# Residual stream held in a three-deep SBUF ring between pipeline legs, instead of a round trip through DRAM; gather rings shortened to pay for it

A Trainium2 kernel in raw Bass, reviewed for correctness before it was run.

## The reference

~~~python
import math
import jax, jax.numpy as jnp
from jax import lax
import numpy as np
D_MODEL = 1024
BATCH = 1
SEQ = 512
DEPTH = 2
CHUNK = 64
RMS_EPS = 1e-6
SSM_GROUP = 16
SSM_WIDTH = D_MODEL // 4
SSM_GROUPS = SSM_WIDTH // SSM_GROUP
SSM_STATE = 64
GMLP_HEADS = 4
GMLP_HEAD_DIM = 64
GMLP_WIDTH = GMLP_HEADS * GMLP_HEAD_DIM
GMLP_BLOCK = 128
ATT_HEADS = 8
ATT_HEAD_DIM = 64
ATT_WIDTH = ATT_HEADS * ATT_HEAD_DIM
KV_RANK = 128
IDX_HEADS = 4
IDX_DIM = 64
TOPK_MAX = 256
Q_BLOCK = 128
MIX_WIDTH = SSM_WIDTH + GMLP_WIDTH + ATT_WIDTH
IN_SIZES = (SSM_WIDTH, GMLP_WIDTH, GMLP_WIDTH, ATT_WIDTH, KV_RANK, IDX_HEADS * IDX_DIM, IDX_DIM, IDX_HEADS)
IN_WIDTH = sum(IN_SIZES)
IN_SPLITS = [sum(IN_SIZES[:i + 1]) for i in range(len(IN_SIZES) - 1)]
PEER_HEADS = 8
PEER_KEY_DIM = 128
PEER_N_KEYS = 128
PEER_N_EXPERTS = PEER_N_KEYS * PEER_N_KEYS
PEER_TOPK = 16
PEER_TOKEN_BLOCK = 128
kernel_name = "hybrid_s5_gmlp_dsa_peer_adaln"
def rms_norm(x, g):
    xf = x.astype(jnp.float32)
    y = xf * lax.rsqrt(jnp.mean(xf * xf, axis=-1, keepdims=True) + RMS_EPS)
    return (y * g.astype(jnp.float32)).astype(x.dtype)
def ssm_mixer(u, a_re_log, a_im, b_re, b_im, c_re, c_im, d_skip, log_dt, w_glu, b_glu):
    f32 = jnp.float32
    Bsz, L, _ = u.shape
    uf = u.astype(f32)
    ug = uf.reshape(Bsz, L, SSM_GROUPS, SSM_GROUP)
    lam_re = -jnp.exp(a_re_log.astype(f32))
    lam_im = a_im.astype(f32)
    dt = jnp.exp(log_dt.astype(f32))[:, None]
    mag = jnp.exp(lam_re * dt)
    abar_re = mag * jnp.cos(lam_im * dt)
    abar_im = mag * jnp.sin(lam_im * dt)
    den = lam_re * lam_re + lam_im * lam_im
    p = abar_re - 1.0
    q = abar_im
    f_re = (p * lam_re + q * lam_im) / den
    f_im = (q * lam_re - p * lam_im) / den
    br = b_re.astype(f32)
    bi = b_im.astype(f32)
    bb_re = f_re[..., None] * br - f_im[..., None] * bi
    bb_im = f_re[..., None] * bi + f_im[..., None] * br
    bu_re = jnp.einsum('gph,blgh->blgp', bb_re, ug)
    bu_im = jnp.einsum('gph,blgh->blgp', bb_im, ug)
    a_re_t = jnp.broadcast_to(abar_re, bu_re.shape)
    a_im_t = jnp.broadcast_to(abar_im, bu_re.shape)
    def combine(left, right):
        a1r, a1i, b1r, b1i = left
        a2r, a2i, b2r, b2i = right
        return (a1r * a2r - a1i * a2i,
                a1r * a2i + a1i * a2r,
                a2r * b1r - a2i * b1i + b2r,
                a2r * b1i + a2i * b1r + b2i)
    _, _, s_re, s_im = lax.associative_scan(combine, (a_re_t, a_im_t, bu_re, bu_im), axis=1)
    y = (jnp.einsum('ghp,blgp->blgh', c_re.astype(f32), s_re)
         - jnp.einsum('ghp,blgp->blgh', c_im.astype(f32), s_im))
    y = y.reshape(Bsz, L, SSM_WIDTH) + d_skip.astype(f32) * uf
    yg = jax.nn.gelu(y)
    out = yg * jax.nn.sigmoid(yg @ w_glu.astype(f32) + b_glu.astype(f32))
    return out.astype(u.dtype)
def gmlp_mixer(u, v, w_sp, b_sp):
    Bsz, L, _ = u.shape
    nb = L // GMLP_BLOCK
    vf = v.reshape(Bsz, nb, GMLP_BLOCK, GMLP_HEADS, GMLP_HEAD_DIM).astype(jnp.float32)
    mu = jnp.mean(vf, axis=-1, keepdims=True)
    var = jnp.mean(jnp.square(vf - mu), axis=-1, keepdims=True)
    vn = ((vf - mu) * lax.rsqrt(var + RMS_EPS)).astype(v.dtype)
    chunk_id = jnp.arange(GMLP_BLOCK) // CHUNK
    mask = chunk_id[:, None] >= chunk_id[None, :]
    w = jnp.where(mask[None], w_sp, 0.0)
    mixed = jnp.einsum('hts,bnshd->bnthd', w, vn) + b_sp.T[None, None, :, :, None]
    out = u.reshape(Bsz, nb, GMLP_BLOCK, GMLP_HEADS, GMLP_HEAD_DIM) * mixed
    return out.reshape(Bsz, L, GMLP_WIDTH)
def dsa_mixer(q, c_kv, q_idx, k_idx, w_idx, w_uk, w_uv):
    f32 = jnp.float32
    Bsz, L = q.shape[0], q.shape[1]
    topk = min(TOPK_MAX, L // 4)
    nqb = L // Q_BLOCK
    slopes = jnp.exp2(-8.0 * (jnp.arange(ATT_HEADS, dtype=f32) + 1.0) / ATT_HEADS)
    q_abs = jnp.einsum('blhd,hdr->blhr', q, w_uk) * (ATT_HEAD_DIM ** -0.5)
    w_scaled = w_idx * (IDX_HEADS ** -0.5)
    key_chunk = jnp.arange(L) // CHUNK
    b_ix = jnp.arange(Bsz)[:, None, None]
    def to_blocks(a):
        return jnp.moveaxis(a.reshape((Bsz, nqb, Q_BLOCK) + a.shape[2:]), 1, 0)
    def block_fn(args):
        qa, qi, wi, qpos = args
        s = jnp.einsum('bthd,bsd->bths', qi, k_idx) * (IDX_DIM ** -0.5)
        score = jnp.einsum('bth,bths->bts', wi, jax.nn.relu(s)).astype(f32)
        adm = key_chunk[None, :] <= (qpos // CHUNK)[:, None]
        score = jnp.where(adm[None], score, -jnp.inf)
        sel_score, sel = lax.top_k(score, topk)
        valid = jnp.isfinite(sel_score)
        kv = c_kv[b_ix, sel]
        logits = jnp.einsum('bthr,btkr->bthk', qa, kv).astype(f32)
        dist = jnp.abs(qpos[None, :, None] - sel).astype(f32)
        logits = logits - slopes[None, None, :, None] * dist[:, :, None, :]
        logits = jnp.where(valid[:, :, None, :], logits, -jnp.inf)
        probs = jax.nn.softmax(logits, axis=-1).astype(kv.dtype)
        return jnp.einsum('bthk,btkr->bthr', probs, kv)
    qpos_blocks = jnp.arange(L).reshape(nqb, Q_BLOCK)
    o = lax.map(block_fn, (to_blocks(q_abs), to_blocks(q_idx), to_blocks(w_scaled), qpos_blocks))
    o = jnp.moveaxis(o, 0, 1).reshape(Bsz, L, ATT_HEADS, KV_RANK)
    out = jnp.einsum('blhr,hrd->blhd', o, w_uv)
    return out.reshape(Bsz, L, ATT_WIDTH)
def peer_ffn(h, w_q, sub_k1, sub_k2, peer_u, peer_v):
    f32 = jnp.float32
    Bsz, L, D = h.shape
    half = PEER_KEY_DIM // 2
    q = (h @ w_q).reshape(Bsz, L, PEER_HEADS, 2, half)
    s1 = jnp.einsum('blhd,nd->blhn', q[..., 0, :], sub_k1).astype(f32)
    s2 = jnp.einsum('blhd,nd->blhn', q[..., 1, :], sub_k2).astype(f32)
    v1, i1 = lax.top_k(s1, PEER_TOPK)
    v2, i2 = lax.top_k(s2, PEER_TOPK)
    ncand = PEER_TOPK * PEER_TOPK
    cand = (v1[..., :, None] + v2[..., None, :]).reshape(Bsz, L, PEER_HEADS, ncand)
    cand_idx = (i1[..., :, None] * PEER_N_KEYS + i2[..., None, :]).reshape(Bsz, L, PEER_HEADS, ncand)
    top_s, pos = lax.top_k(cand, PEER_TOPK)
    experts = jnp.take_along_axis(cand_idx, pos, axis=-1)
    gates = jax.nn.softmax(top_s, axis=-1).astype(h.dtype)
    n_tok = Bsz * L
    nb = n_tok // PEER_TOKEN_BLOCK
    hk = PEER_HEADS * PEER_TOPK
    hb = h.reshape(nb, PEER_TOKEN_BLOCK, D)
    eb = experts.reshape(nb, PEER_TOKEN_BLOCK, hk)
    gb = gates.reshape(nb, PEER_TOKEN_BLOCK, hk)
    def block_fn(args):
        hx, e, g = args
        act = jax.nn.gelu(jnp.einsum('tkd,td->tk', peer_u[e], hx))
        return jnp.einsum('tk,tkd->td', g * act, peer_v[e])
    out = lax.map(block_fn, (hb, eb, gb))
    return out.reshape(Bsz, L, D)
def setup_inputs(seed: int = 0) -> dict:
    key = jax.random.key(seed)
    ks = iter(jax.random.split(key, 40))
    D = D_MODEL
    NL = DEPTH
    def nrm(shape, scale):
        return jax.random.normal(next(ks), shape, jnp.float32) * scale
    x = nrm((BATCH, SEQ, D), 1.0)
    c = nrm((BATCH, D), 1.0)
    norm1_g = 1.0 + nrm((NL, D), 0.02)
    norm2_g = 1.0 + nrm((NL, D), 0.02)
    w_mod = nrm((NL, D, 6 * D), 0.5 * D ** -0.5)
    b_mod = nrm((NL, 6 * D), 0.02)
    w_in = nrm((NL, D, IN_WIDTH), D ** -0.5)
    ssm_a_re_log = math.log(0.5) + nrm((NL, SSM_GROUPS, SSM_STATE), 0.01)
    ssm_a_im = math.pi * jnp.arange(SSM_STATE, dtype=jnp.float32)[None, None, :] + nrm((NL, SSM_GROUPS, SSM_STATE), 0.01)
    ssm_b_re = nrm((NL, SSM_GROUPS, SSM_STATE, SSM_GROUP), (2 * SSM_GROUP) ** -0.5)
    ssm_b_im = nrm((NL, SSM_GROUPS, SSM_STATE, SSM_GROUP), (2 * SSM_GROUP) ** -0.5)
    ssm_c_re = nrm((NL, SSM_GROUPS, SSM_GROUP, SSM_STATE), 2.0 * SSM_STATE ** -0.5)
    ssm_c_im = nrm((NL, SSM_GROUPS, SSM_GROUP, SSM_STATE), 2.0 * SSM_STATE ** -0.5)
    ssm_d = nrm((NL, SSM_WIDTH), 0.5)
    ssm_log_dt = jax.random.uniform(next(ks), (NL, SSM_GROUPS), jnp.float32, math.log(1e-3), math.log(1e-1))
    ssm_w_glu = nrm((NL, SSM_WIDTH, SSM_WIDTH), SSM_WIDTH ** -0.5)
    ssm_b_glu = nrm((NL, SSM_WIDTH), 0.02)
    gmlp_w_sp = nrm((NL, GMLP_HEADS, GMLP_BLOCK, GMLP_BLOCK), 0.05)
    gmlp_b_sp = 1.0 + nrm((NL, GMLP_HEADS, GMLP_BLOCK), 0.02)
    kv_norm_g = 1.0 + nrm((NL, KV_RANK), 0.02)
    w_uk = nrm((NL, ATT_HEADS, ATT_HEAD_DIM, KV_RANK), KV_RANK ** -0.5)
    w_uv = nrm((NL, ATT_HEADS, KV_RANK, ATT_HEAD_DIM), KV_RANK ** -0.5)
    w_out = nrm((NL, MIX_WIDTH, D), MIX_WIDTH ** -0.5)
    peer_w_q = nrm((NL, D, PEER_HEADS * PEER_KEY_DIM), D ** -0.5)
    peer_k1 = nrm((NL, PEER_N_KEYS, PEER_KEY_DIM // 2), (PEER_KEY_DIM // 2) ** -0.5)
    peer_k2 = nrm((NL, PEER_N_KEYS, PEER_KEY_DIM // 2), (PEER_KEY_DIM // 2) ** -0.5)
    peer_u = nrm((NL, PEER_N_EXPERTS, D), D ** -0.5)
    peer_v = nrm((NL, PEER_N_EXPERTS, D), 0.3)
    final_g = 1.0 + nrm((D,), 0.02)
    return {"x": x, "c": c, "norm1_g": norm1_g, "norm2_g": norm2_g, "w_mod": w_mod, "b_mod": b_mod,
            "w_in": w_in, "ssm_a_re_log": ssm_a_re_log, "ssm_a_im": ssm_a_im, "ssm_b_re": ssm_b_re,
            "ssm_b_im": ssm_b_im, "ssm_c_re": ssm_c_re, "ssm_c_im": ssm_c_im, "ssm_d": ssm_d,
            "ssm_log_dt": ssm_log_dt, "ssm_w_glu": ssm_w_glu, "ssm_b_glu": ssm_b_glu,
            "gmlp_w_sp": gmlp_w_sp, "gmlp_b_sp": gmlp_b_sp, "kv_norm_g": kv_norm_g, "w_uk": w_uk,
            "w_uv": w_uv, "w_out": w_out, "peer_w_q": peer_w_q, "peer_k1": peer_k1, "peer_k2": peer_k2,
            "peer_u": peer_u, "peer_v": peer_v, "final_g": final_g}
def reference(x, c, norm1_g, norm2_g, w_mod, b_mod, w_in, ssm_a_re_log, ssm_a_im, ssm_b_re, ssm_b_im,
              ssm_c_re, ssm_c_im, ssm_d, ssm_log_dt, ssm_w_glu, ssm_b_glu, gmlp_w_sp, gmlp_b_sp,
              kv_norm_g, w_uk, w_uv, w_out, peer_w_q, peer_k1, peer_k2, peer_u, peer_v, final_g):
    Bsz, L, _ = x.shape
    c_act = jax.nn.silu(c)
    for l in range(DEPTH):
        mod = c_act @ w_mod[l] + b_mod[l]
        sh1, sc1, g1, sh2, sc2, g2 = jnp.split(mod[:, None, :], 6, axis=-1)
        h = rms_norm(x, norm1_g[l]) * (1.0 + sc1) + sh1
        proj = h @ w_in[l]
        u_a, u_b, v_b, q, ckv, qi, ki, wi = jnp.split(proj, IN_SPLITS, axis=-1)
        y_a = ssm_mixer(u_a, ssm_a_re_log[l], ssm_a_im[l], ssm_b_re[l], ssm_b_im[l], ssm_c_re[l],
                        ssm_c_im[l], ssm_d[l], ssm_log_dt[l], ssm_w_glu[l], ssm_b_glu[l])
        y_b = gmlp_mixer(u_b, v_b, gmlp_w_sp[l], gmlp_b_sp[l])
        y_c = dsa_mixer(q.reshape(Bsz, L, ATT_HEADS, ATT_HEAD_DIM), rms_norm(ckv, kv_norm_g[l]),
                        qi.reshape(Bsz, L, IDX_HEADS, IDX_DIM), ki, wi, w_uk[l], w_uv[l])
        mix = jnp.concatenate([y_a, y_b, y_c], axis=-1)
        x = x + g1 * (mix @ w_out[l])
        h = rms_norm(x, norm2_g[l]) * (1.0 + sc2) + sh2
        x = x + g2 * peer_ffn(h, peer_w_q[l], peer_k1[l], peer_k2[l], peer_u[l], peer_v[l])
    return rms_norm(x, final_g)
_drawn_inputs = setup_inputs
def setup_inputs(seed=0):
    import zlib
    import numpy as np
    out = dict(_drawn_inputs(seed))
    spreads = {}
    factors = {'norm2_g': 4.541,
     'ssm_a_re_log': 64.0,
     'ssm_a_im': 3.188,
     'ssm_b_re': 3.951,
     'ssm_b_im': 4.426,
     'ssm_c_re': 11.869,
     'ssm_c_im': 10.66,
     'ssm_log_dt': 3.597,
     'ssm_w_glu': 5.136,
     'ssm_b_glu': 24.69,
     'gmlp_b_sp': 7.116,
     'kv_norm_g': 7.329,
     'final_g': 19.527}
    for name, (base, spread) in spreads.items():
        noise = np.random.default_rng([zlib.crc32(name.encode()), seed]).standard_normal(out[name].shape)
        drawn = base * np.exp(spread * noise) if base else spread * noise
        out[name] = __import__('jax').numpy.asarray(drawn.astype(out[name].dtype))
    for name, factor in factors.items():
        out[name] = (out[name] * factor).astype(out[name].dtype)
    return out
~~~

## The kernel before

This version passed the check below.

Parts that the change does not touch are left out, as marked.

~~~python
import math
from contextlib import ExitStack
import numpy as np
import concourse.bass as bass
from concourse import mybir
F32 = mybir.dt.float32
BF16 = mybir.dt.bfloat16
I32 = mybir.dt.int32
U32 = mybir.dt.uint32
ALU = mybir.AluOpType
ACT = mybir.ActivationFunctionType
AXX = mybir.AxisListType.X
D = 1024
T = 128
SEQ = 512
NB = SEQ // T
DEPTH = 2
KT = D // 128
EPS = 1e-6
IN_W = 1732
AH, AHD, RANK = 8, 64, 128
IH = 4
TOPK = 128
PH, PK, NKEY = 8, 16, 128
HK = PH * PK
NEXP = NKEY * NKEY
PAR_W, RAW_W = 2820, 288
NC = 4 * 16 + 12 * 4
NU, NV = 11, 11
NSTEP = T // 4
HS, HE = NSTEP // 2, HK // 2
NWM = 4
WML = 31 + 33 * 16
MOD_EARLY = 4
NEG = -1e30
GONE = -3e38
SLOPES = [2.0 ** (-8.0 * (h + 1) / AH) for h in range(AH)]
GELU_A, GELU_S = 0.044715, math.sqrt(2.0 / math.pi)
C_V, C_Q, C_CKV, C_QI, C_KI, C_WI = 512, 768, 1280, 1408, 1664, 1728
GROUPS = [(0, 512), (512, 512), (1024, 512), (1536, IN_W - 1536)]
SHIFT1, SCALE1, GATE1, SHIFT2, SCALE2, GATE2 = range(6)
DOTS = {"start": 5, "projected": [0, 14, 18, 21], "states": 30, "gated": 34, "scored": 38,
        "picked": [38 + (r + 1) * 10 // 16 for r in range(16)], "heads": [48 + (h + 1) * 26 // 8 for h in range(8)],
        "values": 82, "x1": 83, "queries": 95, "routing": [101, 107, 113, 117, 120, 122, 124]}
DOTS_FIRST = {"prepared": [1, 2, 5, 9, 12, 16, 20, 24, 28, 31], "start": 14, "projected": [0, 36, 40, 44],
# ... lines 46 to 48 left out
MIX = {"start": 1, "projected": [2, 3, 4, 5], "states": 6, "gated": 7, "picked": 11,
       "heads": [12, 13, 14, 15, 16, 16, 16, 18], "values": 19, "x1": 20, "h2": 21, "queries": [22, 23], "routing": 28}
MIX_FIRST = dict(MIX, mod=[0, 1, 1, 2, 9, 10, 11, 11, 12, 13, 14, 14], start=3, projected=[4, 6, 7, 8], states=10, gated=12,
# ... lines 52 to 56 left out
def seen(b):
    return (b + 1) * T
def dots_by(b, stage, i=None):
    n = (DOTS_FIRST if is_first(b) else DOTS)[stage]
    return n if i is None else n[i]
def mix_by(b, stage, i=None):
    n = (MIX_FIRST if is_first(b) else MIX)[stage]
    return n if i is None else n[i]
NAMES = """x_in idx_moved bsp_in ss1 h_ready hT_ps hT_sb proj_ps proj_sb ki_cached bu_ps bu_used prods y_ps glu_in glu_th
yg_ready z_ps z_th vn_ready ckvn_ready g_ps mix_ready ckvT_ps ckv_cached sc_ps relu_sb qa_ps qa_sb
lg_ps nmax exp_done p_ready pt_ps pt_sb o_ps o_sb yc_ps yc_sb out_ps x1_ready ss2 h2_ready
h2T_ps h2T_sb pq_ps pq_sb s_ps top_ready gexp routed chain act_pre act_th w_ready wT_ps wT_sb wm_ready dots
mixed xn_ready x1_loaded x1_saved cc_exp crep_ready e_ready e_ps mod_ps mod_sb gained b_loaded b2_loaded g2_saved g2_in hh_ps hh_sb params par_in part_ps part_sb bb_in w_l0 w_l1
gain_in state_re xo_ready x_out""".split()
def build(nc, A, out):
    ctx = ExitStack()
    with ctx:
        def sb(name, cols, dt=F32, rows=128):
            return ctx.enter_context(nc.sbuf_tensor(name, [rows, cols], dt))
        def ps(name, cols):
            return ctx.enter_context(nc.psum_tensor(name, [128, cols], F32))
        ringU = [sb(f"ringU{i}", D) for i in range(NU)]
        ringV = [sb(f"ringV{i}", D) for i in range(NV)]
        wm = [sb(f"wm{i}", WML) for i in range(2)]
        wring = [sb(f"wring{i}", KT * 512) for i in range(2)]
        gate1 = sb("gate1", D)
        mcol = sb("mcol", 32)
        wk = sb("wk", 4 * D)
        xs, hh, hT = sb("xs", D), sb("hh", D), sb("hT", D)
        mixT = sb("mixT", D)
        pr = sb("pr", 3 * 512 + 260)
        g2g = sb("g2g", D)
        cosT, sinT = sb("cosT", D), sb("sinT", D)
        BBre, BBim = sb("BBre", 256), sb("BBim", 256)
        nCre, crep = sb("nCre", 256), sb("crep", KT * 32)
        par = sb("par", PAR_W)
        wglu, wuk, wuv, wsT = (par[:, i * 512:(i + 1) * 512] for i in range(4))
        kT, kvg, CCre, nCim = par[:, 2048:2176], par[:, 2176:2304], par[:, 2304:2560], par[:, 2560:2816]
        dsk, bgh = par[:, 2816:2818], par[:, 2818:2820]
        bsp = mixT[0:1, 512:1024]
        ckv_all, ckvT_all, kiT_all = sb("ckv_all", 512), sb("ckvT_all", 512), sb("kiT_all", 512)
# ... lines 98 to 110 left out
        sm = wk[:, 3584:3584 + 40 * 8]
        raw, c_in = wk[:, 0:RAW_W], wk[:, 280:288]
        iota16, iotaH = sb("iota16", 16), sb("iotaH", 16 * PH, BF16)
        cols = sb("cols", 64)
        it = sb("it", 16, I32)
        state = sb("state", 16)
        py = ps("py", D)
        pj = [ps("pj0", 512), ps("pj1", 512)]
        pw = ps("pw", 2 * 512)
        h2p = ps("h2p", D)
        x_mid = nc.dram_tensor("x_mid", [SEQ, D], F32, kind="Internal").ap()
        g2_row = nc.dram_tensor("g2_row", [1, D], F32, kind="Internal").ap()
        x_mix = nc.dram_tensor("x_mix", [SEQ, D], F32, kind="Internal").ap()
        ux = A["peer_u"].rearrange("l e d -> (l e) d")
        vx = A["peer_v"].rearrange("l e d -> (l e) d")
        def col(i, n=1):
            return cols[:, i:i + n]
        def mod_col(i, k, n=1):
            at = {SHIFT1: 0, SCALE1: 8, SHIFT2: 16, SCALE2: 24}[i] + k
            return mcol[:, at:at + n]
        def mod_place(n):
            i, half = divmod(n, 2)
            if i in (GATE1, GATE2):
                return (gate1 if i == GATE1 else hh)[:, half * 512:(half + 1) * 512], 512
            return mod_col(i, 4 * half, 4), 4
# ... lines 136 to 140 left out
        S = {n: ctx.enter_context(nc.semaphore(n)) for n in NAMES}
        nums = sorted(s.num for s in S.values())
        assert nums == list(range(nums[0], nums[0] + len(nums)))
        arrive = ctx.enter_context(nc.semaphore("arrive"))
        go = {e: ctx.enter_context(nc.semaphore("go_" + e)) for e in ("pool", "act", "pe", "dve")}
        landU = [ctx.enter_context(nc.semaphore(f"landU{i}")) for i in range(NU)]
        landV = [ctx.enter_context(nc.semaphore(f"landV{i}")) for i in range(NV)]
        consts = ctx.enter_context(nc.semaphore("consts"))
# ... lines 149 to 173 left out
        def parameter_loads(eng, l):
            eng.dma_start(par[:, :], A["par"][l]).then_inc(S["par_in"], 16)
        block = ctx.enter_context(nc.Block())
        @block.gpsimd
        def _(pool):
# ... lines 179 to 191 left out
            for p in range(0, 128, 32):
                pool.wait_ge(consts, 11 + p // 32)
                pool.memset(sums[p:p + 1, :], 1.0).then_inc(consts, 1)
            def leg(l, b, mixers, u, v_, g):
                def fetch_u(n, k, idx):
                    buf, land, _ = up_row(n, k)
# ... lines 198 to 211 left out
                for i in range(0, T - min(NU, NV), 4):
                    if u is not None:
                        for r in range(NU + i, min(NU + i + 4, T)):
                            pool.wait_ge(S["dots"], r - NU + 1)
                            fetch_u(g, r, idx_g)
                        for r in range(NV + i, min(NV + i + 4, T)):
# ... lines 218 to 222 left out
                            if r - off >= NV:
                                pool.wait_ge(S["mixed"], r - NV + 1 - off)
                            fetch_v(down_row(g, r), r, idxP[g % 2] if r >= HE else idxP[(g - 1) % 2], int(r < HE))
                    elif v_ is not None:
                        for r in range(NU + NV + i, min(NU + NV + i + 4, HE)):
                            pool.wait_ge(S["mixed"], r - NU - NV + 1)
                            fetch_v(tail_row(r), r, idxP[(2 * NB) % 2], 1)
                if u is not None:
                    for r in range(NV):
                        pool.wait_ge(S["mixed"], T - NV + r + 1 - off)
                        fetch_v(down_row(g + 1, r), r, idxP[g % 2], 1)
                    if not mixers:
                        for r in range(NV, NU + NV):
                            pool.wait_ge(S["dots"], HK - NU - NV + r + 1)
                            fetch_v(tail_row(r), r, idxP[g % 2], 1)
                    pool.wait_ge(S["dots"], HK)
                else:
                    if v_ is not None:
                        pool.wait_ge(S["mixed"], HE)
                if mixers:
                    pool.wait_ge(S["routed"], 1)
                pool.sem_inc(arrive, 1)
                if mixers:
                    for k in range(NU):
                        fetch_u(g + 1, k, idx_w)
                pool.wait_ge(go["pool"], 1)
                pool.sem_inc(go["pool"], -1)
            legs(pool, leg)
        @block.scalar
        def _(a):
            a.wait_ge(consts, 20)
            def leg(l, b, mixers, u, v_, g):
                off = tiles(g)
                e0 = off // (4 * NWM)
                spread, mixed, most = [e0], [off // 4], [HS // NWM]
                def columns(n):
                    if v_ is None and u is None:
                        return
                    ahead = min(most[0], mixed[0] // NWM + 2)
                    assert n <= mixed[0] or -(-n // NWM) <= ahead, (n, mixed[0])
                    while spread[0] < ahead:
                        e = spread[0]
                        if e - e0 >= 2:
                            a.wait_ge(S["mixed"], 16 * (e - 1) - off)
                        for lo, at in ((0, 0), (64, HS)):
                            a.activation(wm[e % 2][lo:lo + 64, 31:WML].rearrange("p (j i s) -> p j i s", j=4, s=33)[:, :, :, at],
# ... lines 269 to 289 left out
                def modulation(n0, n1):
                    for m in range(n0, n1, 2):
                        for n in (m, m + 1):
                            a.wait_ge(S["part_ps"], 4 * (n + 1))
                            copy(hT[:, (n % 2) * 512:(n % 2 + 1) * 512], pw[:, (n % 2) * 512:(n % 2 + 1) * 512], "part_sb")
                        for n in (m, m + 1):
                            a.wait_ge(S["mod_ps"], n + 1)
                            dst, width = mod_place(n)
                            copy(dst, pw[:, (n % 2) * 512:(n % 2) * 512 + width], "mod_sb")
                            columns(mix_by(b, "mod", n))
                if mixers:
                    if is_first(b):
                        if l > 0:
                            parameter_loads(a, l)
                        a.wait_ge(S["params"], 32)
                        a.activation(cols[:, CACT:CACT + 8], c_in, ACT.Exp, scale=-1.0).then_inc(S["cc_exp"], 1)
                        if l == 0:
                            modulation(0, MOD_EARLY)
# ... lines 308 to 310 left out
                    a.wait_ge(S["x_in"], 16)
                    a.activation(pr[:, 512:1536], xs[:, :], ACT.Square, accum_out=col(SS1)).then_inc(S["ss1"], 1)
                    columns(mix_by(b, "start"))
                    if is_first(b):
                        a.wait_ge(S["gained"], 1)
                    for n in range(2):
                        a.wait_ge(S["hT_ps"], n + 1)
# ... lines 318 to 342 left out
                    W = seen(b)
# ... lines 344 to 347 left out
                    if is_first(b):
                        a.wait_ge(S["g2_saved"], 16)
                    for n in range(2):
                        a.wait_ge(S["qa_ps"], n + 1)
# ... lines 352 to 367 left out
                    for h in range(AH):
                        a.wait_ge(S["nmax"], h + 1)
                        if h >= 2:
                            a.wait_ge(S["pt_ps"], h - 1)
# ... lines 372 to 384 left out
                    columns(mix_by(b, "values"))
                    a.wait_ge(S["x1_ready"], 2)
                    columns(mix_by(b, "x1"))
                    a.activation(hT[:, :], xs[:, :], ACT.Square, accum_out=col(SS2)).then_inc(S["ss2"], 1)
                    columns(mix_by(b, "h2"))
                    if is_first(b):
                        a.wait_ge(S["gained"], 2)
                    for n in range(2):
                        a.wait_ge(S["h2T_ps"], n + 1)
                        modulated(n, SHIFT2, SCALE2, "h2T_sb")
                    columns(mix_by(b, "queries", 0))
                    for n in range(2):
                        a.wait_ge(S["pq_ps"], n + 1)
                        copy(pr[:, n * 512:(n + 1) * 512], pj[n][:, :], "pq_sb")
                        if n == 0:
                            for i in range(2):
                                a.wait_ge(S["hh_ps"], i + 1)
                                copy(hh[:, i * 512:(i + 1) * 512], pw[:, i * 512:(i + 1) * 512], "hh_sb")
                            columns(mix_by(b, "queries", 1))
# ... lines 404 to 413 left out
                if u is not None:
                    while mixed[0] < NSTEP:
                        columns(min(NSTEP, mixed[0] + NWM))
                    squashed(1)
                    turned(1, pj[1][:, 0:128])
                meet(a, "act")
            legs(a, leg)
        @block.tensor
        def _(t):
            t.wait_ge(consts, 15)
            def leg(l, b, mixers, u, v_, g):
                off = tiles(g)
                done = [off // 4]
                e0 = off // (4 * NWM)
                def summed(r):
                    return tail_row(r) if u is None else down_row(g, r)
                def mix(n):
                    if v_ is None and u is None:
                        return
                    while done[0] < min(n, NSTEP if u is not None else HS):
                        m = done[0]
                        e, i = divmod(m, NWM)
                        t.wait_ge(S["wm_ready"], 2 * (e + 1 - e0))
                        if m == HS and v_ is not None:
                            t.wait_ge(S["xn_ready"], 1)
                        for j in range(4):
                            _, land, count = summed(4 * m + j)
                            t.wait_ge(land, count)
                        for c in range(2):
                            for j in range(4):
# ... lines 444 to 447 left out
                                if c == 1:
                                    mm.then_inc(S["mixed"], 1)
                        done[0] += 1
                def weights_turned(dst, half):
# ... lines 452 to 468 left out
                def modulation(m):
                    for n in (m, m + 1):
                        wt = weights()
                        if n >= 2:
                            t.wait_ge(S["mod_sb"], n - 1)
                        at = (n % 2) * 512
                        for k in range(KT):
# ... lines 476 to 478 left out
                            if k >= 4:
                                mm.then_inc(S["part_ps"], 1)
                    for n in (m, m + 1):
                        t.wait_ge(S["part_sb"], n + 1)
                        at = (n % 2) * 512
                        part = hT[:, (n % 2) * 512:(n % 2 + 1) * 512]
                        if n // 2 in (GATE1, GATE2):
                            if n == 2 * GATE2:
                                t.wait_ge(S["b2_loaded"], 16)
                            t.matmul(pw[:, at:at + 512], sums[:, :], part, start=True, stop=False)
                            t.matmul(pw[:, at:at + 512], ones[0:1, :], mod_place(n)[0][0:1, :],
                                     start=False, stop=True).then_inc(S["mod_ps"], 1)
                        else:
                            for f in range(4):
                                mm = t.matmul(pw[:, at + f:at + f + 1], part[:, f * 128:(f + 1) * 128], sums[:, 0:1],
                                              start=True, stop=True)
                            mm.then_inc(S["mod_ps"], 1)
                        mix(mix_by(b, "mod", n))
                if u is not None:
                    t.wait_ge(S["idx_moved"], 4)
                if mixers:
                    if is_first(b):
                        t.wait_ge(S["crep_ready"], 1)
                        t.wait_ge(S["b_loaded"], 16)
                        for m in range(0, MOD_EARLY, 2):
                            modulation(m)
# ... lines 505 to 566 left out
                    if is_first(b):
                        t.wait_ge(S["e_ready"], 1)
                        t.wait_ge(S["mod_sb"], MOD_EARLY)
                        for i in range(2):
                            turn(pw[:, i * 128:(i + 1) * 128], wk[:, 512 + i * 128:640 + i * 128])
                            turn(pw[:, 256 + i * 128:384 + i * 128], wk[:, 768 + i * 128:896 + i * 128], "e_ps" if i else None)
                        t.wait_ge(S["bb_in"], 2)
                        injected(0)
                        injected(1)
# ... lines 576 to 612 left out
                    if is_first(b):
                        modulation(10)
                        t.wait_ge(S["mod_sb"], 12)
                    t.wait_ge(S["bu_used"], 2)
                    W = seen(b)
# ... lines 618 to 636 left out
                    def logits(h):
                        if h >= 2:
                            t.wait_ge(S["nmax"], h - 1)
                        q = hh[:, (h % 2) * 512 + (h // 2) * 128:(h % 2) * 512 + (h // 2 + 1) * 128]
                        t.matmul(pw[:, (h % 2) * 512:(h % 2) * 512 + W], q, ckvT_all[:, 0:W],
# ... lines 642 to 701 left out
                    for n in range(2):
                        wt = weights()
                        for f in range(4):
                            mm = across(pj[n][:, f * 128:(f + 1) * 128], wt, 512, f * 128, 128)
                            if is_first(b) and n == 1 and f == 0:
                                t.wait_ge(S["pq_sb"], 1)
                                t.wait_ge(S["hh_sb"], 2)
                                key_scores(range(4))
                        mm.then_inc(S["pq_ps"], 1)
# ... lines 711 to 714 left out
                    t.wait_ge(S["pq_sb"], 2)
                    t.wait_ge(S["hh_sb"], 2)
                    key_scores(range(4, 8) if is_first(b) else range(8))
                    mix(mix_by(b, "routing"))
# ... lines 719 to 734 left out
        def _(v):
            v.wait_ge(consts, 15)
            v.tensor_copy(nd0[:, :], wk[:, 0:512].bitcast(I32)).then_inc(consts, 1)
            v.tensor_copy(col(PCOL), it[:, 0:1]).then_inc(consts, 1)
            v.tensor_copy(iota16[:, :], wk[:, 512:528].bitcast(I32)).then_inc(consts, 1)
            v.wait_ge(consts, 18)
            v.tensor_copy(iotaH[:, :].rearrange("p (a h) -> p a h", h=PH),
                          iota16[:, :].unsqueeze(2).broadcast_to([128, 16, PH])).then_inc(consts, 1)
            v.tensor_scalar(col(HALF), col(PCOL), 64.0, None, ALU.is_ge).then_inc(consts, 1)
            v.wait_ge(consts, 20)
            def leg(l, b, mixers, u, v_, g):
                done, chained = [0], [0]
                def link(ins):
                    chained[0] += 1
                    ins.then_inc(S["chain"], 1)
                    v.wait_ge(S["chain"], chained[0])
                def note(ins):
                    chained[0] += 1
                    ins.then_inc(S["chain"], 1)
                def settled():
                    v.wait_ge(S["chain"], chained[0])
                def gathered(n):
                    if u is None:
                        return
                    while done[0] < n:
# ... lines 760 to 765 left out
                        done[0] += 1
                def activate(half):
                    hs = slice(half * HE, (half + 1) * HE)
                    v.wait_ge(S["dots"], (half + 1) * HE)
                    link(v.tensor_tensor(wts[:, hs], acts[:, hs], acts[:, hs], ALU.mult))
                    link(v.tensor_scalar(wts[:, hs], wts[:, hs], GELU_A, 1.0, ALU.mult, ALU.add))
                    v.tensor_tensor(wts[:, hs], wts[:, hs], acts[:, hs], ALU.mult).then_inc(S["act_pre"], 1)
                def weigh(half):
                    hs = slice(half * HE, (half + 1) * HE)
                    v.wait_ge(S["act_th"], half + 1)
                    link(v.scalar_tensor_tensor(wts[:, hs], wts[:, hs], 1.0, acts[:, hs], ALU.add, ALU.mult))
                    v.tensor_tensor(wts[:, hs], wts[:, hs], gate_g[:, hs], ALU.mult).then_inc(S["w_ready"], 1)
                xn = wk[:, D:2 * D]
                def finished():
                    v.wait_ge(S["mixed"], HE)
                    v.wait_ge(S["x1_loaded"], 16)
                    link(v.tensor_tensor(py[:, :], py[:, :], g2g[:, :], ALU.mult))
                    if v_[0] < DEPTH - 1:
                        v.tensor_tensor(xn, xn, py[:, :], ALU.add).then_inc(S["xn_ready"], 1)
                    else:
                        link(v.tensor_tensor(xn, xn, py[:, :], ALU.add))
                        v.tensor_tensor_reduce(out=py[:, :], in0=xn, in1=xn, scale=1.0, scalar=0.0,
                                               op0=ALU.mult, op1=ALU.add, accum_out=col(SS1)).then_inc(S["xn_ready"], 1)
                        v.wait_ge(S["xn_ready"], 1)
                        link(v.tensor_scalar(col(SS1), col(SS1), 1.0 / D, EPS, ALU.mult, ALU.add))
                        rsqrt(col(RS1), col(SS1), it[:, 2:3])
                def final_gain():
                    if v_ is not None and v_[0] == DEPTH - 1:
                        v.wait_ge(S["gain_in"], 16)
                        v.scalar_tensor_tensor(xn, xn, col(RS1), wk[:, 2 * D:3 * D], ALU.mult, ALU.mult).then_inc(S["xo_ready"], 1)
                        v.wait_ge(S["xo_ready"], 1)
                def rsqrt(dst, src, bits):
# ... lines 798 to 822 left out
                def discretised():
                    v.wait_ge(S["cc_exp"], 1)
                    e = cols[:, CACT:CACT + 8]
                    link(v.tensor_scalar(e, e, 1.0, None, ALU.add))
                    link(v.reciprocal(e, e))
                    link(v.tensor_tensor(e, e, c_in, ALU.mult))
                    v.tensor_copy(crep[:, :].rearrange("p (k m) -> p k m", k=KT),
                                  e.unsqueeze(2).broadcast_to([128, KT, 32])).then_inc(S["crep_ready"], 1)
                    gathered(dots_by(b, "prepared", 0))
                    gathered(dots_by(b, "prepared", 1))
# ... lines 833 to 879 left out
                def parameters(mag, lre, aim, cr, ci, t1, t2):
# ... lines 881 to 936 left out
                    settled()
                    v.tensor_copy(m8[:, :], mag).then_inc(S["e_ready"], 1)
                    gathered(dots_by(b, "prepared", 9))
                    v.wait_ge(S["par_in"], 16)
                    note(v.tensor_scalar(nCre[:, :], CCre, -1.0, None, ALU.mult))
                    note(v.tensor_scalar(nCim, nCim, -1.0, None, ALU.mult))
# ... lines 943 to 947 left out
                    link(v.tensor_tensor(col(LIMP), col(LIMP), col(PCOL), ALU.subtract))
                    v.wait_ge(S["e_ps"], 1)
                    v.tensor_copy(BBre[:, :], pw[:, 0:256]).then_inc(S["bb_in"], 1)
                    v.tensor_copy(BBim[:, :], pw[:, 256:512]).then_inc(S["bb_in"], 1)
                def gained(shift, scale, gain, count):
                    sh, sc = mod_col(shift, 0, 8), mod_col(scale, 0, 8)
                    v.wait_ge(S["params"], 32)
                    note(v.tensor_tensor(sh, sh, gcol[:, 16:24] if shift == SHIFT1 else gcol[:, 32:40], ALU.add))
                    link(v.tensor_tensor(sc, sc, gcol[:, 24:32] if scale == SCALE1 else gcol[:, 40:48], ALU.add))
# ... lines 957 to 961 left out
                def mixer():
# ... lines 963 to 1048 left out
                    W = seen(b)
# ... lines 1050 to 1074 left out
                    if is_first(b):
                        v.wait_ge(S["mod_sb"], 10)
                        gained(SHIFT2, SCALE2, gcol[:, 8:16], 2)
                    def scale_p(h):
                        v.wait_ge(S["exp_done"], h + 1)
                        link(v.reciprocal(col(RD + h), col(DEN + h)))
                        P = wk[:, 3072 + (h % 2) * 512:3072 + (h % 2) * 512 + W]
                        v.tensor_scalar(P, P, col(RD + h), None, ALU.mult).then_inc(S["p_ready"], 1)
                    for h in range(AH):
# ... lines 1084 to 1086 left out
                        L = wk[:, 2048 + (h % 2) * 512:2048 + (h % 2) * 512 + W]
                        v.tensor_tensor_reduce(out=L, in0=D_, in1=pw[:, (h % 2) * 512:(h % 2) * 512 + W], scale=-SLOPES[h],
                                               scalar=-GONE, op0=ALU.add, op1=ALU.min,
                                               accum_out=col(NM + h)).then_inc(S["nmax"], 1)
                        if h >= 1:
                            scale_p(h - 1)
# ... lines 1093 to 1102 left out
                    for n in range(2):
                        v.wait_ge(S["out_ps"], n + 1)
                        ns = slice(n * 512, (n + 1) * 512)
                        link(v.tensor_tensor(wk[:, ns], pj[n][:, :], gate1[:, ns], ALU.mult))
                        v.tensor_tensor(xs[:, ns], xs[:, ns], wk[:, ns], ALU.add).then_inc(S["x1_ready"], 1)
                    v.wait_ge(S["x1_ready"], 2)
                    gathered(dots_by(b, "x1"))
                    v.wait_ge(S["ss2"], 1)
# ... lines 1111 to 1174 left out
                    note(v.tensor_scalar(pb, cpi, 12, None, ALU.bitwise_and))
                    note(v.tensor_scalar(pd, cpi, 3, None, ALU.bitwise_and))
                    note(v.tensor_copy(keys.rearrange("p (s a h) -> p s h a", s=2, a=16),
                                       vix[:, :].rearrange("p (s h a) -> p s h a", s=2, h=8)))
                    settled()
                    def by_head(x):
                        return x.rearrange("p (h j) -> p h j", h=8)
                    def by_place(x):
                        return x.rearrange("p (j h) -> p h j", h=8)
                    note(v.scalar_tensor_tensor(by_place(abf[:, 0:128]), by_head(pc), 12.0, by_head(pa), ALU.subtract, ALU.max))
                    link(v.scalar_tensor_tensor(pb, cpi, 64.0, pb, ALU.is_lt, ALU.mult))
                    link(v.tensor_tensor(by_place(abf[:, 128:256]), by_head(pb), by_head(pd), ALU.add))
                    if v_ is not None:
                        v.wait_ge(S["x_out"], 16)
                    eq = wk[:, 0:2048].bitcast(BF16)
                    for half in range(2):
                        hit = eq[:, half * 2048:(half + 1) * 2048]
                        hit4 = hit.rearrange("p (a j h) -> p a j h", a=16, j=16)
                        src = abf[:, half * 128:(half + 1) * 128].rearrange("p (j h) -> p j h", h=8)
                        key = keys[:, half * 128:(half + 1) * 128].rearrange("p (a h) -> p a h", h=8)
                        number = iotaH[:, :].rearrange("p (a h) -> p a h", h=8)
                        link(v.tensor_tensor(hit4, src.unsqueeze(1).broadcast_to([128, 16, 16, 8]),
                                             number.unsqueeze(2).broadcast_to([128, 16, 16, 8]), ALU.is_equal))
                        link(v.tensor_tensor(hit4, hit4, key.unsqueeze(2).broadcast_to([128, 16, 16, 8]), ALU.mult))
                        for n in (1024, 512, 256, 128):
                            link(v.tensor_tensor(hit[:, 0:n], hit[:, 0:n], hit[:, n:2 * n], ALU.add))
# ... lines 1201 to 1233 left out
                if mixers:
                    v.wait_ge(S["hh_sb"], 2)
                    note(v.tensor_copy(h2p[:, :], hh[:, :]))
                    note(v.tensor_copy(gate_g[:, :], gate_w[:, :]))
                    note(v.tensor_copy(idx_g[:, :], idx_w[:, :]))
                meet(v, "dve")
            legs(v, leg)
        @block.sync
        def _(sp):
            sp.wait_ge(consts, 20)
            def bcast(row, n=128):
                return row.partition_broadcast(n)
            def leg(l, b, mixers, u, v_, g):
                wn = [0 if is_first(b) else 2]
                users = [("proj_ps", i + 1) for i in range(4)]
                if is_first(b):
                    users = ([("part_ps", 4 * (i + 1)) for i in range(MOD_EARLY)] + users
                             + [("part_ps", 4 * (i + 1)) for i in range(MOD_EARLY, 12)])
                users += [("out_ps", 1), ("out_ps", 2), ("pq_ps", 1), ("pq_ps", 2)]
                def weights(src, c0, width):
                    n = wn[0]
                    wn[0] += 1
                    if n >= 2:
                        sem, count = users[n - 2]
                        sp.wait_ge(S[sem], count)
                    sp.dma_start(wring[n % 2][:, 0:KT * width], src[:, KT * c0:KT * (c0 + width)]).then_inc(S[f"w_l{n % 2}"], 16)
                def passed():
                    if v_ is None:
                        return
                    gl, gb = v_
                    rows = bass.ds(gb * T, T)
                    if mixers:
                        sp.wait_ge(S["nmax"], 1)
                    sp.dma_start(wk[:, D:2 * D], x_mix[rows, :]).then_inc(S["x1_loaded"], 16)
                    if gl == DEPTH - 1:
                        if mixers:
                            sp.wait_ge(S["exp_done"], AH)
                        sp.dma_start(wk[:, 2 * D:3 * D], bcast(A["final_g"])).then_inc(S["gain_in"], 16)
                        sp.wait_ge(S["xo_ready"], 1)
                        sp.dma_start(out.rearrange("o s d -> (o s) d")[rows, :], wk[:, D:2 * D]).then_inc(S["x_out"], 16)
                    else:
                        sp.wait_ge(S["xn_ready"], 1)
                        sp.dma_start(x_mid[rows, :], wk[:, D:2 * D]).then_inc(S["x_out"], 16)
                if mixers:
                    if is_first(b):
                        sp.dma_start(raw, A["raw"][l]).then_inc(S["params"], 16)
                        sp.dma_start(gcol[:, :], A["gcol"][l]).then_inc(S["params"], 16)
                        sp.dma_start(gate1[0:1, :], A["b_gate"][l, 0:1, :]).then_inc(S["b_loaded"], 16)
                    src = A["x"].rearrange("o s d -> (o s) d") if l == 0 else x_mid
                    sp.dma_start(xs[:, :], src[bass.ds(b * T, T), :]).then_inc(S["x_in"], 16)
                    if is_first(b):
                        for n in range(MOD_EARLY):
                            weights(A["w_mod"][l], n * 512, 512)
                    for c0, width in GROUPS if is_first(b) else GROUPS[2:]:
                        weights(A["w_in"][l], c0, width)
                        if c0 == GROUPS[2][0]:
                            sp.dma_start(bsp[0:1, :], A["gmlp_b_sp"][l].rearrange("(o h) t -> o (h t)", o=1)).then_inc(S["bsp_in"], 16)
                    if is_first(b):
                        sp.wait_ge(S["hT_ps"], 2)
                        sp.dma_start(hh[0:1, :], A["b_gate"][l, 1:2, :]).then_inc(S["b2_loaded"], 16)
                        for n in range(MOD_EARLY, 12):
                            weights(A["w_mod"][l], n * 512, 512)
                        sp.wait_ge(S["mod_sb"], 12)
                        sp.dma_start(g2_row[:, :], hh[0:1, :]).then_inc(S["g2_saved"], 16)
                    for c0 in (0, 512):
                        weights(A["w_out"][l], c0, 512)
                    passed()
                    for c0 in (0, 512):
                        weights(A["peer_w_q"][l], c0, 512)
                    sp.wait_ge(S["x1_ready"], 2)
                    sp.dma_start(x_mix[bass.ds(b * T, T), :], xs[:, :]).then_inc(S["x1_saved"], 16)
                    for c0, width in GROUPS[:2]:
                        weights(A["w_in"][l], c0, width)
                if not mixers:
                    passed()
                if v_ is not None:
                    sp.wait_ge(S["x_out"], 16)
                if mixers and b == 1:
                    sp.dma_start(g2g[:, :], g2_row[0, :].partition_broadcast(128)).then_inc(S["g2_in"], 16)
                    sp.wait_ge(S["g2_in"], 16)
                if mixers:
                    sp.wait_ge(S["x1_saved"], 16)
                    for i in range(2):
                        sp.wait_ge(S[f"w_l{i}"], 16 * ((wn[0] - (0 if is_first(b) else 2)) // 2))
                sp.wait_ge(arrive, 4)
                sp.sem_inc(arrive, -4)
                sp.sem_clear(range(nums[0], nums[-1] + 1))
                for s in go.values():
                    sp.sem_inc(s, 1)
            legs(sp, leg)
_INS = ["x", "gmlp_b_sp", "peer_u", "peer_v", "final_g"]
def in_groups(w, widths):
    out = np.empty((DEPTH, 128, KT * w.shape[2]), np.float32)
    c0 = 0
# ... lines 1328 to 1368 left out
def kernel(**inputs):
# ... lines 1370 to 1375 left out
    for name, a in host.items():
        arrays[f"in_{name}"] = a
        A[name] = nc.dram_tensor(f"in_{name}", a.shape, mybir.dt.from_np(a.dtype), kind="ExternalInput").ap()
    out = nc.dram_tensor("out", (1, SEQ, D), F32, kind="ExternalOutput").ap()
# ... lines 1380 to 1383 left out
~~~

## The change

Each tile's post-mixer residual must survive two further legs until its expert sum is complete. The earlier version stored it to the DRAM buffer `x_mix` and reloaded it into `wk[:, D:2*D]`. This version keeps it in place in one of three SBUF buffers selected by `g % 3`, and the leg that finishes the tile picks it up as `xsr[(g + 1) % 3]`. That removes one store and one load per leg, two semaphores, and Vector's waits on `x1_loaded` and `x_out`. The space comes from cutting both expert-row rings from 11 to 10 slots.

~~~diff
--- before.py
+++ after.py
@@ -25,9 +25,9 @@
 HK = PH * PK
 NEXP = NKEY * NKEY
 PAR_W, RAW_W = 2820, 288
 NC = 4 * 16 + 12 * 4
-NU, NV = 11, 11
+NU, NV = 10, 10
 NSTEP = T // 4
 HS, HE = NSTEP // 2, HK // 2
 NWM = 4
 WML = 31 + 33 * 16
@@ -65,9 +65,9 @@
 NAMES = """x_in idx_moved bsp_in ss1 h_ready hT_ps hT_sb proj_ps proj_sb ki_cached bu_ps bu_used prods y_ps glu_in glu_th
 yg_ready z_ps z_th vn_ready ckvn_ready g_ps mix_ready ckvT_ps ckv_cached sc_ps relu_sb qa_ps qa_sb
 lg_ps nmax exp_done p_ready pt_ps pt_sb o_ps o_sb yc_ps yc_sb out_ps x1_ready ss2 h2_ready
 h2T_ps h2T_sb pq_ps pq_sb s_ps top_ready gexp routed chain act_pre act_th w_ready wT_ps wT_sb wm_ready dots
-mixed xn_ready x1_loaded x1_saved cc_exp crep_ready e_ready e_ps mod_ps mod_sb gained b_loaded b2_loaded g2_saved g2_in hh_ps hh_sb params par_in part_ps part_sb bb_in w_l0 w_l1
+mixed xn_ready cc_exp crep_ready e_ready e_ps mod_ps mod_sb gained b_loaded b2_loaded g2_saved g2_in hh_ps hh_sb params par_in part_ps part_sb bb_in w_l0 w_l1
 gain_in state_re xo_ready x_out""".split()
 def build(nc, A, out):
     ctx = ExitStack()
     with ctx:
@@ -81,9 +81,10 @@
         wring = [sb(f"wring{i}", KT * 512) for i in range(2)]
         gate1 = sb("gate1", D)
         mcol = sb("mcol", 32)
         wk = sb("wk", 4 * D)
-        xs, hh, hT = sb("xs", D), sb("hh", D), sb("hT", D)
+        xsr = [sb(f"xs{i}", D) for i in range(3)]
+        hh, hT = sb("hh", D), sb("hT", D)
         mixT = sb("mixT", D)
         pr = sb("pr", 3 * 512 + 260)
         g2g = sb("g2g", D)
         cosT, sinT = sb("cosT", D), sb("sinT", D)
@@ -119,9 +120,8 @@
         pw = ps("pw", 2 * 512)
         h2p = ps("h2p", D)
         x_mid = nc.dram_tensor("x_mid", [SEQ, D], F32, kind="Internal").ap()
         g2_row = nc.dram_tensor("g2_row", [1, D], F32, kind="Internal").ap()
-        x_mix = nc.dram_tensor("x_mix", [SEQ, D], F32, kind="Internal").ap()
         ux = A["peer_u"].rearrange("l e d -> (l e) d")
         vx = A["peer_v"].rearrange("l e d -> (l e) d")
         def col(i, n=1):
             return cols[:, i:i + n]
@@ -252,8 +252,9 @@
         def _(a):
             a.wait_ge(consts, 20)
             def leg(l, b, mixers, u, v_, g):
                 off = tiles(g)
+                xs = xsr[g % 3]
                 e0 = off // (4 * NWM)
                 spread, mixed, most = [e0], [off // 4], [HS // NWM]
                 def columns(n):
                     if v_ is None and u is None:
@@ -422,8 +423,9 @@
         def _(t):
             t.wait_ge(consts, 15)
             def leg(l, b, mixers, u, v_, g):
                 off = tiles(g)
+                xs = xsr[g % 3]
                 done = [off // 4]
                 e0 = off // (4 * NWM)
                 def summed(r):
                     return tail_row(r) if u is None else down_row(g, r)
@@ -743,8 +745,9 @@
             v.tensor_scalar(col(HALF), col(PCOL), 64.0, None, ALU.is_ge).then_inc(consts, 1)
             v.wait_ge(consts, 20)
             def leg(l, b, mixers, u, v_, g):
                 done, chained = [0], [0]
+                xs = xsr[g % 3]
                 def link(ins):
                     chained[0] += 1
                     ins.then_inc(S["chain"], 1)
                     v.wait_ge(S["chain"], chained[0])
@@ -774,12 +777,11 @@
                     hs = slice(half * HE, (half + 1) * HE)
                     v.wait_ge(S["act_th"], half + 1)
                     link(v.scalar_tensor_tensor(wts[:, hs], wts[:, hs], 1.0, acts[:, hs], ALU.add, ALU.mult))
                     v.tensor_tensor(wts[:, hs], wts[:, hs], gate_g[:, hs], ALU.mult).then_inc(S["w_ready"], 1)
-                xn = wk[:, D:2 * D]
+                xn = xsr[(g + 1) % 3][:, :]
                 def finished():
                     v.wait_ge(S["mixed"], HE)
-                    v.wait_ge(S["x1_loaded"], 16)
                     link(v.tensor_tensor(py[:, :], py[:, :], g2g[:, :], ALU.mult))
                     if v_[0] < DEPTH - 1:
                         v.tensor_tensor(xn, xn, py[:, :], ALU.add).then_inc(S["xn_ready"], 1)
                     else:
@@ -1183,10 +1185,8 @@
                         return x.rearrange("p (j h) -> p h j", h=8)
                     note(v.scalar_tensor_tensor(by_place(abf[:, 0:128]), by_head(pc), 12.0, by_head(pa), ALU.subtract, ALU.max))
                     link(v.scalar_tensor_tensor(pb, cpi, 64.0, pb, ALU.is_lt, ALU.mult))
                     link(v.tensor_tensor(by_place(abf[:, 128:256]), by_head(pb), by_head(pd), ALU.add))
-                    if v_ is not None:
-                        v.wait_ge(S["x_out"], 16)
                     eq = wk[:, 0:2048].bitcast(BF16)
                     for half in range(2):
                         hit = eq[:, half * 2048:(half + 1) * 2048]
                         hit4 = hit.rearrange("p (a j h) -> p a j h", a=16, j=16)
@@ -1243,8 +1243,9 @@
             sp.wait_ge(consts, 20)
             def bcast(row, n=128):
                 return row.partition_broadcast(n)
             def leg(l, b, mixers, u, v_, g):
+                xs, xold = xsr[g % 3], xsr[(g + 1) % 3]
                 wn = [0 if is_first(b) else 2]
                 users = [("proj_ps", i + 1) for i in range(4)]
                 if is_first(b):
                     users = ([("part_ps", 4 * (i + 1)) for i in range(MOD_EARLY)] + users
@@ -1261,20 +1262,17 @@
                     if v_ is None:
                         return
                     gl, gb = v_
                     rows = bass.ds(gb * T, T)
-                    if mixers:
-                        sp.wait_ge(S["nmax"], 1)
-                    sp.dma_start(wk[:, D:2 * D], x_mix[rows, :]).then_inc(S["x1_loaded"], 16)
                     if gl == DEPTH - 1:
                         if mixers:
                             sp.wait_ge(S["exp_done"], AH)
                         sp.dma_start(wk[:, 2 * D:3 * D], bcast(A["final_g"])).then_inc(S["gain_in"], 16)
                         sp.wait_ge(S["xo_ready"], 1)
-                        sp.dma_start(out.rearrange("o s d -> (o s) d")[rows, :], wk[:, D:2 * D]).then_inc(S["x_out"], 16)
+                        sp.dma_start(out.rearrange("o s d -> (o s) d")[rows, :], xold[:, :]).then_inc(S["x_out"], 16)
                     else:
                         sp.wait_ge(S["xn_ready"], 1)
-                        sp.dma_start(x_mid[rows, :], wk[:, D:2 * D]).then_inc(S["x_out"], 16)
+                        sp.dma_start(x_mid[rows, :], xold[:, :]).then_inc(S["x_out"], 16)
                 if mixers:
                     if is_first(b):
                         sp.dma_start(raw, A["raw"][l]).then_inc(S["params"], 16)
                         sp.dma_start(gcol[:, :], A["gcol"][l]).then_inc(S["params"], 16)
@@ -1299,10 +1297,8 @@
                         weights(A["w_out"][l], c0, 512)
                     passed()
                     for c0 in (0, 512):
                         weights(A["peer_w_q"][l], c0, 512)
-                    sp.wait_ge(S["x1_ready"], 2)
-                    sp.dma_start(x_mix[bass.ds(b * T, T), :], xs[:, :]).then_inc(S["x1_saved"], 16)
                     for c0, width in GROUPS[:2]:
                         weights(A["w_in"][l], c0, width)
                 if not mixers:
                     passed()
@@ -1311,9 +1307,8 @@
                 if mixers and b == 1:
                     sp.dma_start(g2g[:, :], g2_row[0, :].partition_broadcast(128)).then_inc(S["g2_in"], 16)
                     sp.wait_ge(S["g2_in"], 16)
                 if mixers:
-                    sp.wait_ge(S["x1_saved"], 16)
                     for i in range(2):
                         sp.wait_ge(S[f"w_l{i}"], 16 * ((wn[0] - (0 if is_first(b) else 2)) // 2))
                 sp.wait_ge(arrive, 4)
                 sp.sem_inc(arrive, -4)
~~~

## The check

The check is the build for the chip, then a run in the instruction-level simulator with its race detector on. The run must end, and the outputs must be finite and agree with the reference within bounds. The ways it can end:

A. it passes
B. a data race: two accesses to the same memory (SBUF, PSUM or DRAM) that nothing orders, a PSUM bank conflict among them
C. a semaphore race: a wait that different increments can meet, or an increment or clear that is not ordered with a wait and can change what the wait sees
D. deadlock or hang: instructions wait on each other for ever, whether the build finds the cycle, the simulator stops, or the run times out
E. NaN or inf turns up in an output or on the way
F. wrong values: finite, but they differ from the reference by more than the check allows
G. a read of memory that was never written or still holds another tile's data, or an access out of bounds
H. the build refuses the kernel: no space, an operand or instruction that the hardware rules do not allow, or a check of the builder such as low-precision accumulation
I. the chip stops the program with an error

## The review, before the run

**Which buffer belongs to which tile.** Vector rows below `HE` use `idxP[(g - 1) % 2]`. `g2g` is reloaded only at the end of `b == 1`. Both fit mixers on tile g, dots on tile g-1 and finishing on tile g-2.
- Tile g-2 lives in `xsr[(g-2) % 3]`, which equals `xsr[(g+1) % 3]`, so `xn` and `xold` agree.
- The intervening leg g-1 uses slots (g-1)%3 and g%3, so it does not touch that slot.
- In the drain, leg 8 reads slot 0 for tile 6 and leg 9 reads slot 1 for tile 7. The literal `idxP[(2 * NB) % 2]` confirms leg 8 is numbered 2*NB.
- `g` must be a Python integer: `seen(b)` gives slice widths and `idxP[g % 2]` indexes a list.

**Reuse of a ring slot.** Leg g+1 loads `x_in` into the slot that was `xold` in leg g.
- Sync waits for `xn_ready` or `xo_ready`, stores from `xold`, then waits `x_out` 16 before `arrive` and the clear. The store has finished before the load is issued.
- `finished()` reads bytes written two legs earlier. Vector waited on `x1_ready` 2 then, and barriers lie between.
- The old Sync store of `xs` was not ordered with later Vector work until the leg end. Unseen routing code therefore cannot have reused `xs` as scratch without racing in the passing version.

**Removed waits.**
- `x1_loaded` has no remaining producer or consumer.
- Vector's `x_out` wait protected `wk[:, D:2*D]` against the store. The store now reads `xold`, and `eq` covers only `wk[:, 0:2048]`.
- The final gain sits at 2048:3072, outside `eq`. It keeps its `exp_done` guard and `gain_in` wait.
- Legs 0 and 1 already ran `eq` without the wait.
- `x1_saved` went with its DMA. The names remain one contiguous allocation, so `sem_clear` stays exact.
- The weight-ring counts in `users` are untouched.

**DRAM.** `x_mid` written in leg t+2 is read in leg t+4, still behind the `x_out` wait. The Trainium skill's DMA page makes the full completion count the ordering that matters, and 16 is awaited.

**Space.** 22 + 1 tiles of D columns become 20 + 3, so the total is equal.

**Ring depth and deadlock.** This place deserves the least trust. Pool issues U and V rows alternately in groups of four, so Vector's dots and PE's mixes hold each other back.
- PE step count m needs V row 4m-1. That row needs dots ≥ 4·floor((4m-1-NV)/4)+4, which is 4m-8 for both 11 and 10. PE's side is unchanged.
- `gathered(n)` needs mixed ≥ 4·floor((n-1-NU)/4). This rises by one step only where n ≡ 3 mod 4.

| n | stage | steps before | steps now | PE schedule |
|---|---|---|---|---|
| 51 | heads 0 | 9 | 10 | picked 11 |
| 67 | heads 5 | 13 | 14 | heads reach 14–15 earlier |
| 83 | x1 | 17 | 18 | heads[7] is 18, before `out_ps` |
| 95 | queries | 20 | 21 | h2 is 21 |
| 107 | routing | 23 | 24 | routing runs to 28 |

- For 107, PE must get past `key_scores`. That waits on Scalar copies, and four PSUM banks hold all eight heads. Step 24 needs only 88 dots.
- In the first leg, 31 in "prepared" now needs 5 steps, where 4 sufficed. PE's block waiting on `e_ready` and `bb_in` appears to follow the projection groups, whose mixes reach 6 to 8. If it stood between groups 0 and 1, PE would stop at 4 and both engines would hang. Its indentation and its explicit `injected(0)`, `injected(1)` point to after the projections.
- The rest of the first-leg tables is not visible.

**Ring bounds.** Loops cover rows 10..127, the last group being 126 and 127. Tail rows 20..63 are covered, and the prefetch waits scale with NU and NV. `tail_row` and `down_row` are hidden, but 11 did not divide 128 either, so they cannot rely on divisibility.

**Numerics.** The residual stays fp32, so values are identical. Every ring buffer is loaded before its first read.

Chances: A 79, B 4, C 2, D 8, E 1, F 2, G 1, H 2, I 1.

Forecast: A.

## The result

The version passed the check. It also gave the right result on a Trainium2 chip.

## Why

The check passed and a Trainium2 chip gave the right result. The points below say which lines keep the risky places in order. No partial run or earlier failing try is shown, so every "would have broken" is reasoning and was not run.

**Three slots are just enough.** A tile's residual is loaded and updated in `xsr[g % 3]`. It is finished two legs later as `xsr[(g + 1) % 3]`, and (g - 2) mod 3 equals (g + 1) mod 3. The leg between uses slots (g - 1) % 3 and g % 3, so it leaves that slot alone. With two buffers the third tile's load would have overwritten the first tile's residual before its sum was added. An index of `(g + 2) % 3` would have picked the tile of leg g - 1 and given wrong values.

**Reload of a slot after its store.** The slot stored as `xold` in one leg is the slot `x_in` fills in the next. Sync stores after `sp.wait_ge(S["xn_ready"], 1)` or `xo_ready`. It then runs `sp.wait_ge(S["x_out"], 16)` before `sp.wait_ge(arrive, 4)` and the clear. The Trainium skill's "DMA: Bandwidth & Descriptors" says DMAs on one queue are not ordered by that queue, and that only the full count means completion. Without the `x_out` wait, nothing in legs 8 and 9 would have ordered the store's increment before the clear.

**The Vector wait on `x_out`.** In the earlier version it kept `eq = wk[:, 0:2048].bitcast(BF16)` off the bytes `wk[:, D:2*D]` that the store was still reading. Now `xn`, both stores and the finishing arithmetic all use the ring slot, so that conflict is gone. The gain row at `wk[:, 2 * D:3 * D]` lies beyond `eq` and keeps its `exp_done` and `gain_in` waits. Had one store kept `wk[:, D:2*D]` as its source, it would have sent out bytes that no longer hold the residual and, in a leg that also runs the mixers, could have raced with `eq`.

**The removed DRAM trip.** `x1_saved` and `x1_loaded` lost their DMAs, their waits and their names together. What ordered producer and consumer through DRAM is now Vector's own `v.wait_ge(S["x1_ready"], 2)` in the earlier leg, plus the leg barriers. A leftover wait on a removed name would have failed at the dictionary lookup during the build.

**Shorter gather rings.** Pool interleaves U and V rows in groups of four, so dots and mixes bound each other. Below the last step, step count m still needs 4m - 8 dots by the ring order, with 11 slots or 10; the last step, 32, needs 118 where it needed 117. Reaching n dots needs floor((n - 1 - NU) / 4) steps, one more than before where n leaves 3 modulo 4. At 83 dots this is 18 steps. Vector asks for 83 after `x1_ready` 2, hence after both `out_ps` waits, and `MIX["heads"]` already calls for 18. Step 18 needs 64 dots, and the last entry of `DOTS["heads"]` is 74. A schedule with fewer mixes ahead of a Vector stage could have closed a cycle.

**Bounds and space.** The fetch loop now starts at row 10 and covers rows through 127. Twenty-two ring tiles plus one became twenty plus three, so the total is unchanged.

**Not settled.** The printed lines do not show the loop driver, `up_row`, `down_row`, `tail_row` or all of the first-leg tables. The pass shows that they agree with the new depths for this schedule. It does not show how much slack is left.

## On a chip

A simulator pass leaves open how real DMA completion times interleave: the skill's DMA page says completion is not FIFO per issuing engine, and this kernel awaits the store's full `x_out` count of 16 before the ring slot is reused. Here a Trainium2 chip also gave the right result; whether that holds over many repeated runs is not shown.

## The review in hindsight

The forecast was right. The deciding steps were the slot arithmetic, (g - 2) mod 3 equal to (g + 1) mod 3, and the check that Vector's removed `x_out` wait had lost the access it guarded: "The store now reads `xold`, and `eq` covers only `wk[:, 0:2048]`." The dot-and-step table then covered five of the printed dot counts for the less obvious half of the change, the shorter rings; it left out 39, 43 and 47 in `picked`.

Three weak spots remain. "Legs 0 and 1 already ran `eq` without the wait" proves nothing about the store, because the wait was under `if v_ is not None` and without `v_` there is no store to collide with; the move of `xn` and of the store's source out of `wk[:, D:2*D]` carries the argument. "Vector rows below `HE`" should read V rows, which Pool fetches. The parity in `idxP[(g - 1) % 2]` fits a lag of two legs but cannot fix it.

The position of PE's `bb_in` wait was inferred from indentation and the explicit `injected` calls, with the remaining doubt stated. The run ended, so no hang arose there; it does not show the hidden lines.

## What to carry to other kernels

When a value moves from a DRAM round trip into a rotating SBUF buffer, count the legs it stays live and check that writer, finisher and next loader reach the same slot by the same modulus. For each wait that is deleted, name every pair of accesses it ordered and find where each one went; keep the full-count wait on any store whose source slot is loaded next. If the space comes from shortening another ring, recompute how far each engine must have progressed before the other can go on, at every stage of the schedule.
